# A change to a kernel

A Trainium2 kernel in raw Bass. Each change is traced through the code before it is run; then its result is given, and at the end why.

## The inputs

From the reference program:

~~~python
D_MODEL = 1024
BATCH = 1
SEQ = 512
DEPTH = 2
HEAD_DIM = 64
N_HEADS_TOTAL = D_MODEL // HEAD_DIM
N_HEADS_A = N_HEADS_TOTAL // 4
N_HEADS_B = N_HEADS_TOTAL // 4
N_HEADS_C = N_HEADS_TOTAL // 2
N_KV_C = N_HEADS_C // 4
N_IDX_HEADS = 4
IDX_DIM = HEAD_DIM
TOPK_MAX = 256
WINDOW = 128
BLOCK = 128
ROPE_THETA = 10000.0
NORM_EPS = 1e-6
MIX_WIDTH = N_HEADS_TOTAL * HEAD_DIM
D_FF = -(-8 * D_MODEL // (3 * 256)) * 256
_COLS = (N_HEADS_A * HEAD_DIM, HEAD_DIM, HEAD_DIM,
         N_IDX_HEADS * IDX_DIM, IDX_DIM, N_IDX_HEADS,
         N_HEADS_B * HEAD_DIM, N_HEADS_B * HEAD_DIM, N_HEADS_B * HEAD_DIM,
         N_HEADS_C * HEAD_DIM, N_KV_C * HEAD_DIM, N_KV_C * HEAD_DIM)
IN_COLS = sum(_COLS)
CHUNK = 64
Q_BLOCK = 128
RMS_EPS = 1e-6
SUBLN_EPS = 1e-5
D_MIX = D_MODEL
D_FF_2 = 4 * D_MODEL
DA_WIDTH = D_MIX // 4
DA_V = 64
DA_HEADS = DA_WIDTH // DA_V
DA_QK = DA_V // 2
MLA_WIDTH = D_MIX // 4
MLA_V = 64
MLA_HEADS = MLA_WIDTH // MLA_V
MLA_NOPE = 64
def setup_inputs(seed=0):
    out = dict(first_inputs(seed))
    for name, value in second_inputs(seed + 1).items():
        if name != "x":
            out[name + "_2"] = value
    return out
def setup_inputs(seed=0):
    import zlib
    import numpy as np
    out = dict(_drawn_inputs(seed))
    spreads = {}
    factors = {'ln1': 3.907,
     'ln2': 6.288,
     'qn_a': 8.0,
     'kn_a': 8.0,
     'qn_c': 8.0,
     'kn_c': 8.0,
     'sinks': 22.199,
     'g_out': 5.52,
     'norm_g_2': 16.191,
     'diff_lambda_2': 8.0,
     'diff_subln_g_2': 200.0,
     'mla_q_norm_g_2': 64.0,
     'mla_kv_norm_g_2': 60.127,
     'conv_b_2': 60.176,
     'ssm_norm_g_2': 64.0,
     'b_ada_2': 3.57,
     'a_log_2': 2.69,
     'd_skip_2': 64.0}
    for name, (base, spread) in spreads.items():
        noise = np.random.default_rng([zlib.crc32(name.encode()), seed]).standard_normal(out[name].shape)
        drawn = base * np.exp(spread * noise) if base else spread * noise
        out[name] = jnp.asarray(drawn.astype(out[name].dtype))
    for name, factor in factors.items():
        out[name] = (out[name] * factor).astype(out[name].dtype)
    return out
~~~

## The kernel

This version passes the check below. Parts that the changes do not touch are left out, as marked.

~~~python
import math
from contextlib import ExitStack
import numpy as np
import concourse.bass as bass
from concourse import mybir
F32 = mybir.dt.float32
I32 = mybir.dt.int32
ALU = mybir.AluOpType
ACT = mybir.ActivationFunctionType
AX = mybir.AxisListType
P = 128
SEQ = 512
D = 1024
DEPTH = 2
KT = D // P
QT = SEQ // P
HD = 64
# ... lines 18 to 58 left out
def constants():
    c = np.zeros((P, C_N), np.float32)
    i = np.arange(P)
    c[:, C_IDENT:C_IDENT + P] = np.eye(P)
# ... lines 63 to 66 left out
    c[:, C_STRICTNEG:C_STRICTNEG + P] = np.where(i[:, None] < i[None, :], 0, NEG)
    c[:, C_CAUSALNEG:C_CAUSALNEG + P] = np.where(i[None, :] <= i[:, None], 0, NEG)
    c[:, C_BAND:C_BAND + P] = np.where(i[None, :] > i[:, None], 0, NEG)
    c[:, C_BAND + P:C_BAND + 2 * P] = np.where(i[None, :] <= i[:, None], 0, NEG)
# ... lines 71 to 73 left out
    c[:, C_DELTA:C_DELTA + P] = np.eye(P)
    c[:, C_CHUNK + SEQ - P:C_CHUNK + SEQ] = np.where(i[None, :] // 64 <= i[:, None] // 64, 0, NEG)
    inv = (1.0 / (np.float32(10000.0) ** (np.arange(0, HD, 2, dtype=np.float32) / np.float32(HD)))).astype(np.float32)
    ang = np.arange(SEQ, dtype=np.float32)[None, :] * inv[i % 64 // 2][:, None]
    c[:, C_COS:C_COS + SEQ] = np.cos(ang)
    c[:, C_SIN:C_SIN + SEQ] = np.where(i[:, None] % 2 == 0, -np.sin(ang), np.sin(ang))
# ... lines 80 to 83 left out
    m[:, 8:12] = (i[:, None] // 32) == np.arange(4)[None, :]
# ... lines 85 to 87 left out
    m[:, 12] = np.where(i < HD, 1.0 / 16, 1.0)
    for l in range(DEPTH):
        m[:, 2 + l] = 0.8 - 0.6 * np.exp(-0.3 * l)
    inv2 = (1.0 / (np.float32(10000.0) ** (np.arange(0, 32, 2, dtype=np.float32) / np.float32(32)))).astype(np.float32)
    m[64:96, 4] = inv2[np.arange(32) % 16]
# ... lines 93 to 101 left out
    def after(self, l, k):
        return self.sem, l * self.per + (self.base + k)
# ... lines 104 to 120 left out
        b = group[t % len(group)]
        self.where[job] = (b, self.uses[b])
        self.uses[b] += 1
    def bank(self, l, job):
        return self.where[(l,) + job][0]
    def has(self, l, job):
        return (l,) + job in self.where
    def before(self, l, job):
        b, n = self.where[(l,) + job]
        return self.free[b], n
    def ready(self, l, job):
        b, n = self.where[(l,) + job]
        return self.full[b], n + 1
    def taken(self, l, job):
        b, n = self.where[(l,) + job]
        return self.free[b], n + 1
MAIN = (0, 1, 2, 3)
# ... lines 138 to 149 stand in the diff
GROUPS1 = [("c", 4 * kv, 4, i) for kv in range(2) for i in range(QT)]
GROUPS1 += [("a", 0, 4, 0), ("a", 0, 4, 1), ("a", 0, 2, 2), ("a", 2, 2, 2), ("a", 0, 2, 3), ("a", 2, 2, 3)]
NC1 = 2 * QT
def keys_of(group):
    kind, h, nh, i = group
    return list(range(max(i - 1, 0), i + 1)) if kind == "c" else list(range(i + 1))
def chunks_of(group):
    n = group[2] * len(keys_of(group))
    return [(0, min(n, 4))] + ([(4, n)] if n > 4 else [])
def woven(*streams):
    out = []
    for start, end, chunks in streams:
        for n, chunk_ in enumerate(chunks):
            out.append((start + (end - start) * (n + 0.5) / len(chunks), chunk_))
    return [st for _, chunk_ in sorted(out, key=lambda x: x[0]) for st in chunk_]
def group_slots(groups):
    out = []
    for j in range(len(groups) + 3):
        early, late = [], []
        if 0 <= j - 3 < len(groups):
            early.append(("on", groups[j - 3]))
        if j < len(groups):
            early.append(("sc", groups[j]))
        if 0 <= j - 2 < len(groups):
            late.append(("pv", groups[j - 2]))
        if 0 <= j - 1 < len(groups):
            late.append(("tp", groups[j - 1]))
        if 0 <= j - 3 < len(groups):
            late.append(("ot", groups[j - 3]))
        out += [early, late]
    return out
def stick_slots():
    out = []
    for s in range(4 + 4):
        slot = []
        if 0 <= s - 3 < 4:
            slot.append(("bon", s - 3))
        if 0 <= s - 2 < 4:
            slot.append(("bpv", s - 2))
        if s < 4:
            slot += [("bz", s, 0), ("bz", s, 1), ("bl", s)]
        if 0 <= s - 1 < 4:
            slot += [("br", s - 1, 0), ("br", s - 1, 1), ("be", s - 1)]
        if s < 4:
            slot.append(("bs", s))
        if s - 3 in (1, 3):
            slot.append(("bot", (s - 3) // 2))
        out += [[st] for st in slot]
    return out
# ... lines 199 to 231 left out
def ffn_steps(units, wide, when, after):
    o, turn, at = [], 0, None
    for t, u in enumerate(units):
        if when and t == when[-1] + 2:
            o.append(("mb", at))
# ... lines 237 to 239 left out
            o.append(("S",) + units[t + 2])
        if t in when:
            p = when.index(t)
            o += [("ma", 2 * p), ("ma", 2 * p + 1), ("mt", p)]
        if when and t == when[-1] + 1:
            at = 4 * ((turn + 1) % 2)
            o.append(("mm", at))
        if u[0] == "gu" and u[2] == wide - 1:
            o.append(("turn", u[1]))
        o += after(t)
    return o
def order1(l):
    if l == 0:
        o = [("nq",), ("mg", 0), ("ns", 0)]
        for s in range(1, MOD_FIRST):
            o += [("mg", s), ("mp", s - 1)]
        o += [("mp", MOD_FIRST - 1), ("prep",), ("nh", 0)]
    else:
# ... lines 258 to 292 stand in the diff
    for n in range(KT):
        o += [("wo", 1, n, 1), ("xq", n, 1)] + ([("xa", n - 1, 1)] if n > 1 else [])
        if n == 0:
            o += [("xa", KT - 1, 0)]
        if n == 1:
            o += [("ns", 1, 0), ("nh", 1, 0)]
    o += [("xa", KT - 1, 1), ("early",), ("ns", 1, 1), ("nh", 1, 1), ("tn",)]
    def between(t):
        u = FFN1[t - 1] if t else FFN1[0]
        o = [("xs", 2 * u[2]), ("xs", 2 * u[2] + 1)] if u[0] == "dn" and u[1] == 1 and u[3] == 1 else []
        return o + ([("angles",)] if (l, t) == (DEPTH - 1, len(FFN1) - 3) else [])
    o += ffn_steps(FFN1, 2, PIECE_AT1, between)
    o += [("xs", KT - 2), ("xs", KT - 1)]
    return o
# ... lines 307 to 313 stand in the diff
LAST1[slab_of(1, FFN1[1])] = product(FFN1[1], 2)
LAST1.update({("mod", s): ("mg", s) for s in range(MOD_SLABS) if not MOD_EARLY <= s < MOD_FIRST})
def plan_banks(layers, jobs_of, full, free, base):
    b = Banks(full, free, base)
    for l, steps in enumerate(layers):
        for st in steps:
            for job, group in jobs_of(st):
                b.add((l,) + job, group)
    return b
def unit_jobs(sets, u):
    n = sets.index(u[:3])
    b = 4 * (n % 2)
    return [(product(u, j), (b + j,)) for j in (range(4) if n > 1 else (1, 2))] if opens(u) else []
def early_jobs(sets):
    return [(product(u, j), (4 * n + j,)) for n, u in enumerate(sets[:2]) for j in (0, 3)]
def jobs1(st):
    kind = st[0]
    if kind == "unit":
# ... lines 332 to 334 left out
    if kind == "pj":
        return [(("proj", st[1]), PROJ)] if st[2] == 0 else []
    if kind == "projv":
        return [(st, PROJ)]
    if kind == "wo":
# ... lines 340 to 346 left out
    if kind == "idx":
# ... lines 348 to 352 left out
    if kind == "tp":
        return [(st + (j,), TURN[j:j + 1]) for j in range(len(chunks_of(GROUPS1[st[1]])))]
    if kind == "pss":
        return [(st, OUT)]
    if kind in ("ot", "bot"):
        return [(st, SMALL)]
    if kind in ("mg", "mp"):
# ... lines 360 to 410 left out
def tile2(n):
    return [[("proj", 3)]] if n == 3 else [[("pj", n, 0)], [("pj", n, 1)], [("pj", n, 2)], [("proj", n)]]
def order2(l):
# ... lines 414 to 417 left out
    o += [("projv", 0), ("projv", 1), ("projv", 2), ("projv", 3)]
    o += [st for c in tile2(5) for st in c] + [("conv", 5), ("dt",), ("silu", 0)]
    dense = [c for n in range(4) for c in tile2(n)]
    dense[8] += [("cqss",)]
    dense += [[("kvss",), ("kr",)]]
    dense += [c for n in range(10, 14) for c in tile2(n)]
    dense += [[("silu", 1)]] + [[("mq", h)] for h in range(4)] + [[("mk", h)] for h in range(4)]
    dense += [[("mqr", h)] for h in range(4)] + [[("mv", i)] for i in range(QT)]
# ... lines 426 to 436 left out
    o += woven((0.03, 1.1, dense), (0.1, 0.93, scans))
    slots = group_slots2(range(len(GROUPS2)))
    keys = [c for n in range(14, 18) for c in tile2(n)]
    o += woven((0.01, 1, keys), (-0.15, 0.53, [[("sz",)], [("sn", 0)], [("sn", 1)]]),
               (0.1, 1, [c for slot in slots[:NM2] for c in slot]))
    o += woven((0.25, 1, [[("wo", 0, n)] for n in range(KT)]), (-0.15, 1.07, [c for slot in slots[NM2:] for c in slot]))
    for n in range(KT):
        o += [("wo", 1, n, 0)] + ([("ys", 0, n - 1, 0)] if n else [])
    o += [("wo", 1, 0, 1), ("ys", 0, KT - 1, 0), ("wo", 1, 1, 1), ("ys", 0, 0, 1), ("post", 0, 0)]
    todo = [[("xu", k, 0), ("xq", k, 0)] for k in range(KT)]
    for n in range(2, KT):
        m = KT * (n - 1) // (KT - 2)
        o += [("wo", 1, n, 1), ("ys", 0, n - 1, 1)] + [st for c in todo[KT * (n - 2) // (KT - 2):m] for st in c]
# ... lines 450 to 452 left out
    def sums(t):
        u = FFN2[t - 1] if t else FFN2[0]
        return [(s, 1, n) for s in ("ys", "yg") for n in (2 * u[2], 2 * u[2] + 1)] if u[0] == "dn" and u[1] == 1 and u[3] == 1 else []
    o += ffn_steps(FFN2, 1, PIECE_AT2 if l < DEPTH - 1 else (), sums)
# ... lines 457 to 459 left out
SLABS2 = ([("xbc", 0), ("bv", 0), ("cq", 0), ("z", 0), ("mix", 0), ("aqk", 0)]
          + [("wo", s) for s in range(2)] + ffn_slabs(2))
LAST2 = {("xbc", 0): ("proj", 9), ("bv", 0): ("projv", 3), ("cq", 0): ("proj", 2), ("z", 0): ("proj", 13),
         ("mix", 0): ("mv", 3), ("aqk", 0): ("proj", 17)}
LAST2.update({("wo", 0): ("wo", 0, KT - 1), ("wo", 1): ("wo", 1, KT - 1, 1)})
LAST2.update({slab_of(2, u): product(u, 3) for u in FFN2 if closes(u)})
LAST2[slab_of(2, FFN2[1])] = product(FFN2[1], 2)
WIDTHS = {(1, "mod"): SLAB, (1, "qi"): SLAB, (1, "v"): KT * V_N, (1, "kq"): SLAB, (1, "qa"): SLAB, (1, "qb"): SLAB // 2,
          (1, "wo"): SLAB, (1, "gu"): SLAB, (2, "cq"): SLAB, (2, "bv"): KT * (P + 296), (2, "mix"): 1280,
          (2, "xbc"): SLAB, (2, "z"): SLAB, (2, "aqk"): SLAB, (2, "wo"): SLAB, (2, "gu"): SLAB}
# ... lines 470 to 473 left out
def jobs2(st):
    kind = st[0]
# ... lines 476 to 479 left out
    if kind == "pj":
        return [(("proj", st[1]), PROJ)] if st[2] == 0 else []
    if st == ("proj", 3) or kind in ("projv", "mq", "mk", "mv", "wo"):
        return [(st, PROJ)]
    if kind in ("xd", "G"):
# ... lines 485 to 487 left out
    if kind in ("cqss", "kvss", "kr", "mqr", "dtt"):
        return [(st, OUT + SMALL)]
    if kind in ("sn", "ot"):
# ... lines 491 to 499 left out
    if kind in ("ns", "post"):
# ... lines 501 to 514 left out
for _l in range(DEPTH):
    for _key in ([("mod", s) for s in range(MOD_EARLY)] if _l == 0 else []) + SLABS1:
        ALL_SLABS.append((1, _l) + _key)
        if _l == 0 and _key == ("qb", 0):
# ... lines 519 to 522 left out
class Slabs:
    def __init__(self, block, landed):
        self.landed, self.block = landed, block
        self.at = {key: (n % RING, 16 * (n // RING + 1)) for n, key in enumerate(ALL_SLABS)}
    def slot(self, l, key):
        return self.at[(self.block, l) + key][0]
    def ready(self, l, key):
        slot, count = self.at[(self.block, l) + key]
        return self.landed[slot], count
def build(nc, A, out):
    ctx = ExitStack()
    with ctx:
# ... lines 535 to 543 left out
        U = sb("U", [P, 32, SEQ])
        VT = sb("VT", [P, QT, 520])
        SPT = sb("SPT", [P, 6, SEQ])
# ... lines 547 to 595 left out
        def weights(blk, l, u, n):
# ... lines 597 to 608 left out
            sums = [quarters(SPT[:, 3 * (n % 2) + j, 0:P * kp], kp) for j in range(3)]
            return w[:, lo, left], w[:, hi, left], w[:, lo, right], w[:, hi, right], sums
# ... lines 611 to 671 left out
        keys_shared = [sem("keys_shared0"), sem("keys_shared1")]
# ... lines 673 to 681 left out
        s1 = dict(
            mod=sig("mod_ready", 1),
            sq=sig("norm_squares", 2 * KT), ha=sig("half_squares_added", 2 * (KT - 1)), rstd=sig("norm_rstd", 3), xn=sig("norm_scaled", 3 * KT),
            h=sig("h_ready", 3 * KT), psq=sig("head_squares", len(NORMED)),
            prs=sig("head_rstd", len(NORMED)), pn=sig("head_normed", len(NORMED)),
            rope=sig("roped", len(ROPED)),
            pa=sig("head_correction", len(NORMED)), pc=sig("roped_cos", len(ROPED)),
# ... lines 689 to 692 left out
            sc=sig("scores_masked", len(GROUPS1)), ex=sig("exp_done", len(GROUPS1)),
            uq=sig("out_squares", len(GROUPS1)), uv=sig("out_mean", len(GROUPS1)), ur=sig("out_rstd", len(GROUPS1)),
            un=sig("out_normed", len(GROUPS1)),
# ... lines 696 to 703 left out
        taken = sem("mod_taken")
# ... lines 705 to 709 left out
        bk1 = plan_banks(STEPS1, jobs1, full, free, [1] * 8)
# ... lines 711 to 731 left out
        def head_turned(l, n):
            k = roped_at[n]
            return halves_turned[k % 2], 32 * (l * (len(ROPED) // 2) + k // 2 + 1)
        def x_ready(l, k):
            return s2["x"].after(l, k + 1)
        normed_at = {n: k for k, n in enumerate(NORMED)}
        roped_at = {n: k for k, n in enumerate(ROPED)}
        pos_in = sem("pos_in")
        @block.sync
        def _(sp):
# ... lines 742 to 751 left out
            for n, (blk, l, kind, s) in enumerate(ALL_SLABS):
                if n >= RING:
                    b0, l0, k0, s0 = ALL_SLABS[n - RING]
                    sp.wait_ge(*(bk1 if b0 == 1 else bk2).ready(l0, (LAST1 if b0 == 1 else LAST2)[(k0, s0)]))
                w = width(blk, kind, s)
                sp.dma_start(slots[:, n % RING, 0:w], A["slabs"][n, :, 0:w]).then_inc(landed[n % RING], 16)
                if n == RING - 1:
                    for j in range(len(EARLY_SLABS)):
                        sp.dma_start(early_slab(j), A["slabs"][len(ALL_SLABS) + j, :, 0:SLAB]).then_inc(early_in[j], 16)
                if n == MOD_EARLY:
                    sp.dma_start(cst[:, 2 * P:C_MISC], A["consts"][:, 2 * P:C_MISC]).then_inc(tables_in, 16)
                if blk == 1:
                    for t in TURNED_BEHIND.get((kind, s), ()):
                        k = roped_at[t]
                        if t in NORMED:
                            sp.wait_ge(*s1["pn"].after(l, normed_at[t] + 1))
                        else:
                            sp.wait_ge(*bk1.taken(l, ("proj", t)))
                        if k >= 2:
# ... lines 771 to 778 stand in the diff
                                             PT[HD - HD * e:P - HD * e, t, :]).then_inc(keys_shared[SHARED.index(t)], 16)
                    for p in BEHIND1.get((kind, s), ()):
                        if p == 0:
                            sp.wait_ge(*bk1.ready(l, ("wo", 1, 0, 0)))
                        if p >= 2:
                            sp.wait_ge(*ma1.after(l, p - 1))
                        piece(l, p)
                elif l < DEPTH - 1:
                    for p in BEHIND2.get((kind, s), ()):
                        if p == 0:
                            sp.wait_ge(*bk2.ready(l, ("wo", 1, 0, 0)))
                        if p >= 2:
                            sp.wait_ge(*ma2.after(l, p - 1))
                        piece(DEPTH + l, p)
            for half in range(2):
                sp.wait_ge(out_ready[half], QT)
                sp.dma_start(out[0].rearrange("(t p) (a n) -> p t a n", p=P, a=2)[:, :, half, :],
                             U[:, 0:8, :].rearrange("p (t a) n -> p t a n", a=2)[:, :, half, :]).then_inc(out_done, 16)
            sp.wait_ge(out_done, 32)
        @block.gpsimd
        def _(pool):
# ... lines 800 to 806 left out
            def slab_sums(blk, l, n):
# ... lines 808 to 813 left out
                elif blk == 1:
                    pool.wait_ge(*bk1.ready(l, ("wo", 1, 0, 0)))
                else:
                    pool.wait_ge(*bk2.ready(l, ("wo", 1, 0, 0)))
# ... lines 818 to 826 left out
            for l in range(DEPTH):
                for st in STEPS1[l]:
# ... lines 829 to 831 left out
                    elif kind == "pss":
# ... lines 833 to 838 left out
                    elif kind == "rope":
# ... lines 840 to 890 left out
        def _(pe):
# ... lines 892 to 990 left out
            for l in range(DEPTH):
                for st in STEPS1[l]:
# ... lines 993 to 1036 left out
                            c = SIDES[st[2]]
                            pe.wait_ge(*s1["ha"].after(l, (KT - 1) * (st[2] + 1)))
                            mm = pe.matmul(dst[:, c], ones, XQ[:, 0, c], start=True, stop=True)
                        elif l:
                            mm = closing_sums(l - 1, dst)
                        else:
                            for k in range(KT):
                                pe.wait_ge(*first1.after(l, k + 1))
                                mm = pe.matmul(dst[:, :], ones, hT[:, k, :], start=(k == 0), stop=(k == KT - 1))
                        mm.then_inc(*done)
                    elif kind == "tables":
                        pe.wait_ge(tables_in, 16)
                    elif kind in ("pj", "proj"):
                        n = st[1]
                        part = st[2] if kind == "pj" else 3
                        name, col = SLAB_OF_TILE[n]
                        key = (name, 0)
                        b = bk1.bank(l, ("proj", n))
# ... lines 1055 to 1061 stand in the diff
                        if part == 3:
                            mm.then_inc(full[b], 1)
                    elif kind == "projv":
                        i = st[1]
                        pe.wait_ge(*sl1.ready(l, ("v", 0)))
                        w8 = ring[:, sl1.slot(l, ("v", 0)), 0:KT * V_N].rearrange("p (k n) -> p k n", k=KT)
                        gemm(dst[:, 0:V_N], lambda k: hT[:, k, P * i:P * i + P], lambda k: w8[:, k, 0:V_N],
                             KT).then_inc(*done)
                    elif kind == "pss":
                        pe.wait_ge(*s1["psq"].after(l, normed_at[st[1]] + 1))
                        pe.matmul(dst[:, :], bd64, sqb[:, normed_at[st[1]] % 2, :], start=True,
                                  stop=True).then_inc(*done)
                    elif kind == "idx":
                        _, i, hp = st
                        pe.wait_ge(*s1["rope"].after(l, roped_at[KI] + 1))
                        pe.wait_ge(keys_shared[0], 32 * (l + 1))
                        for j in range(2):
                            p = slice(HD * j, HD * j + HD)
                            b = bk1.bank(l, st + (("even", "odd")[j],))
                            pe.matmul(bank[b][:, 0:P * (i + 1)], PT[p, QI + hp, P * i:P * i + P],
                                      PT[p, KI + j, 0:P * (i + 1)], start=True, stop=True).then_inc(full[b], 1)
                    elif kind == "bz":
                        _, h, s = st
                        pe.wait_ge(*bk1.taken(l, ("proj", KB + h // 2)))
                        p = slice(HD * (h % 2), HD * (h % 2) + HD)
                        for kt in (2 * s, 2 * s + 1):
                            b = bk1.bank(l, st + (kt % 2 if s == 0 else 0,))
                            c = 256 if kt == 3 else 0
                            mm = pe.matmul(bank[b][:, c:c + SEQ - P * kt], PT[p, KB + h // 2, P * kt:P * kt + P],
                                           PT[p, QB + h // 2, P * kt:SEQ], start=True, stop=True)
                            if kt != 2:
                                mm.then_inc(full[b], 1)
                    elif kind == "br":
                        _, h, s = st
                        pe.wait_ge(*s1["bsp"].after(l, h + 1))
                        for kt in (2 * s, 2 * s + 1):
                            b = bk1.bank(l, st + (kt % 2 if s == 0 else 0,))
                            c = 256 if kt == 3 else 0
                            for j in range(kt, QT):
                                w = cst[:, C_TRI:C_TRI + P] if j == kt else ones
                                mm = pe.matmul(bank[b][:, c + P * (j - kt):c + SEQ - P * kt], w,
                                               SP[h % 2][:, tri[j]:tri[j + 1]], start=(j == kt), stop=(j == QT - 1))
                            if kt != 2:
                                mm.then_inc(full[b], 1)
# ... lines 1106 to 1112 stand in the diff
                                mm = pe.matmul(dst[:, HD * j:HD * j + HD], Z[h % 2][:, c:c + P],
                                               VT[:, kt, V_B + HD * h:V_B + HD * h + HD], start=(kt == 0), stop=(kt == j))
                        mm.then_inc(*done)
                    elif kind == "bot":
                        hp = st[1]
                        pe.wait_ge(*s1["bn"].after(l, 2 * hp + 2))
                        for i in range(QT):
                            mm = pe.transpose(dst[:, P * i:P * i + P], sqb[:, hp, P * i:P * i + P], ident)
                        mm.then_inc(*done)
                    elif kind == "sc":
                        g = st[1]
                        c, h0, nh, i = GROUPS1[g]
                        ks = keys_of(GROUPS1[g])
                        q, k, g4 = (QC, KC, h0 // 4) if c == "c" else (QA, KI, 1)
                        n = P * len(ks)
                        pe.wait_ge(*s1["rope"].after(l, 1 + max(roped_at[t] for t in (k, q + h0 // 2, q + (h0 + nh) // 2 - 1))))
                        pe.wait_ge(keys_shared[c == "c"], 32 * (l + 1))
                        for h in range(h0, h0 + nh):
                            p = slice(HD * (h % 2), HD * (h % 2) + HD)
                            b = bk1.bank(l, st + (("even", "odd")[h % 2],))
                            at = n * ((h - h0) // 2)
                            mm = pe.matmul(bank[b][:, at:at + n], PT[p, q + h // 2, P * i:P * i + P],
                                           PT[p, k + (g4 != h % 2), P * ks[0]:P * ks[-1] + P], start=True, stop=True)
                            if h >= h0 + nh - 2:
                                mm.then_inc(full[b], 1)
                    elif kind == "tp":
                        g = st[1]
                        c, h0, nh, i = GROUPS1[g]
                        nk = len(keys_of(GROUPS1[g]))
                        pe.wait_ge(*s1["ex"].after(l, g + 1))
                        for part, (a, z) in enumerate(chunks_of(GROUPS1[g])):
                            b = bk1.bank(l, st + (part,))
                            for m in range(a, z):
                                j, hh = m // nh, m % nh
                                mm = pe.transpose(bank[b][:, P * (m - a):P * (m - a) + P],
                                                  rowS[g % 2][:, P * (nk * hh + j):P * (nk * hh + j) + P], ident)
                            mm.then_inc(full[b], 1)
                    elif kind == "pv":
                        g = st[1]
# ... lines 1152 to 1158 stand in the diff
                            for j, kb in enumerate(ks):
                                m = j * nh + hh
                                mm = pe.matmul(dst[:, HD * hh:HD * hh + HD], rowT[g % 2][:, P * m:P * m + P],
                                               VT[:, kb, v:v + HD], start=(j == 0), stop=(j == len(ks) - 1))
                        mm.then_inc(*done)
                    elif kind == "ot":
                        g = st[1]
                        pe.wait_ge(*s1["un"].after(l, g + 1))
                        for t in range(GROUPS1[g][2] // 2):
                            mm = pe.transpose(dst[:, P * t:P * t + P], onat[g % 2][:, P * t:P * t + P], ident)
                        mm.then_inc(*done)
                    elif kind == "wo":
                        s, n = st[1:3]
                        if n == 0 and st[3:] != (1,):
                            for g in range(NC1) if s == 0 else range(NC1, len(GROUPS1)):
                                pe.wait_ge(*bk1.taken(l, ("ot", g)))
                            if s == 1:
                                pe.wait_ge(*bk1.taken(l, ("bot", 0)))
                                pe.wait_ge(*bk1.taken(l, ("bot", 1)))
                        pe.wait_ge(*sl1.ready(l, ("wo", s)))
                        w4 = ring[:, sl1.slot(l, ("wo", s)), :].rearrange("p (k n) -> p k n", k=4)
# ... lines 1180 to 1182 left out
            for l in range(DEPTH):
                for st in STEPS2[l]:
# ... lines 1185 to 1215 left out
                    elif st == ("proj", 3):
                        pe.wait_ge(*bk2.taken(l, ("projv", QT - 1)))
# ... lines 1218 to 1221 left out
                    elif kind in ("pj", "proj"):
# ... lines 1223 to 1229 left out
                        b = bk2.bank(l, ("proj", n))
# ... lines 1231 to 1237 left out
                    elif kind == "projv":
# ... lines 1239 to 1249 left out
                    elif kind in ("kr", "mqr"):
                        t = KR if kind == "kr" else MQ + st[1]
                        pe.wait_ge(*bk2.taken(l, ("proj", 3) if kind == "kr" else ("mq", st[1])))
# ... lines 1253 to 1280 left out
                    elif kind == "sc":
# ... lines 1282 to 1285 left out
                        if c == "m":
                            pe.wait_ge(*s2["mr"].after(l, 5))
                            pe.wait_ge(*bk2.taken(l, ("mk", 3)))
                            for hh in range(nh):
                                b = banks[hh % 2]
                                at = n * (hh // 2)
                                mm = pe.matmul(bank[b][:, at:at + n], U[0:96, MQ + h0 + hh, P * i:P * i + P],
# ... lines 1293 to 1295 left out
                        else:
                            pe.wait_ge(*bk2.taken(l, ("proj", 17)))
# ... lines 1298 to 1363 left out
                    elif kind == "wo":
# ... lines 1365 to 1370 left out
                        pe.wait_ge(*sl2.ready(l, ("wo", s)))
                        w4 = ring[:, sl2.slot(l, ("wo", s)), :].rearrange("p (k n) -> p k n", k=4)
# ... lines 1373 to 1395 left out
        def _(act):
# ... lines 1397 to 1407 left out
            for l in range(DEPTH):
# ... lines 1409 to 1411 left out
                for st in STEPS1[l]:
# ... lines 1413 to 1426 left out
                    elif kind == "xq":
                        _, k, s = st
                        act.wait_ge(*bk1.taken(l, ("wo", 1, k, s)))
# ... lines 1430 to 1442 left out
                    elif kind == "mg":
# ... lines 1444 to 1447 left out
                        if sl == MOD_FIRST:
                            act.wait_ge(*s1["rope"].after(l, len(ROPED)))
# ... lines 1450 to 1452 left out
                    elif kind == "proj":
                        n = st[1]
                        act.wait_ge(*bk1.ready(l, st))
                        if n in NORMED:
                            k = normed_at[n]
                            if k >= 2:
                                act.wait_ge(*bk1.ready(l, ("pss", NORMED[k - 2])))
                            act.activation(sqb[:, k % 2, :], src[:, :], ACT.Square).then_inc(*s1["psq"].up())
                        act.activation(PT[:, n, :], src[:, :], ACT.Copy,
                                       scale=cst[:, C_MISC + 12:C_MISC + 13] if n == KI else 1.0).then_inc(*freed)
                    elif kind == "projv":
                        act.wait_ge(*bk1.ready(l, st))
                        act.activation(VT[:, st[1], 0:V_N], src[:, 0:V_N], ACT.Copy).then_inc(*freed)
                    elif kind == "pss":
# ... lines 1467 to 1478 left out
                    elif kind == "idx":
                        _, i, hp = st
                        n = P * (i + 1)
                        if (i, hp) != (1, 0):
                            act.wait_ge(*s1["ru"].after(l, 2 * (i - 1) + hp - 1 if hp else 2 * (i - 1)) if 2 * (i - 1) + hp >= 2
                                        else s1["rl"].after(l, 1))
                        for j in range(2):
                            b = bk1.bank(l, st + (("even", "odd")[j],))
                            act.wait_ge(full[b], bk1.ready(l, st + (("even", "odd")[j],))[1])
                            act.activation(relu[:, 2 * hp + j, 0:n], bank[b][:, 0:n], ACT.Relu).then_inc(free[b], 1)
# ... lines 1489 to 1511 left out
                    elif kind == "bpv":
# ... lines 1513 to 1516 left out
                        else:
                            act.wait_ge(*s1["pn"].after(l, len(NORMED)))
                        at = sqb[:, h // 2, :].rearrange("p (j d) -> p j d", j=4)[:, :, HD * (h % 2):HD * (h % 2) + HD]
                        act.activation(at, src[:, 0:HALF].rearrange("p (j d) -> p j d", j=4), ACT.Copy).then_inc(*freed)
                        act.wait_ge(*bk1.taken(l, st))
                        act.activation(rb[:, h % 2, 0:HALF].rearrange("p (j d) -> p j d", j=4), at, ACT.Square).then_inc(
# ... lines 1523 to 1535 left out
                    elif kind == "sc":
                        g = st[1]
                        c, h0, nh, i = GROUPS1[g]
                        n = P * len(keys_of(GROUPS1[g]))
# ... lines 1540 to 1547 left out
                    elif kind == "tp":
# ... lines 1549 to 1551 left out
                        for part, (a, z) in enumerate(chunks_of(GROUPS1[g])):
# ... lines 1553 to 1556 left out
                    elif kind == "pv":
                        g = st[1]
                        n = HD * GROUPS1[g][2]
# ... lines 1560 to 1566 left out
                    elif kind == "on":
                        g = st[1]
                        nh = GROUPS1[g][2]
# ... lines 1570 to 1574 left out
                    elif kind == "ot":
                        g = st[1]
                        c, h0, nh, i = GROUPS1[g]
# ... lines 1578 to 1603 left out
            for l in range(DEPTH):
# ... lines 1605 to 1627 left out
                for st in STEPS2[l]:
# ... lines 1629 to 1640 left out
                    elif kind == "xq":
                        _, k, s = st
                        act.wait_ge(*s2["xh"].after(l, KT * s + k + 1))
                        act.wait_ge(*bk2.ready(l, ("wo", 1, KT - 1, s)))
# ... lines 1645 to 1657 left out
                    elif kind == "proj":
# ... lines 1659 to 1664 left out
                    elif kind == "projv":
# ... lines 1666 to 1690 left out
                    elif kind == "silu":
# ... lines 1692 to 1695 left out
                        else:
                            for t in range(4):
                                act.wait_ge(*bk2.taken(l, ("proj", 10 + t)))
# ... lines 1699 to 1776 left out
                    elif kind == "wo" and st[1] == 0:
# ... lines 1778 to 1818 left out
        def _(dve):
# ... lines 1820 to 1911 left out
            for l in range(DEPTH):
# ... lines 1913 to 1918 left out
                for st in STEPS1[l]:
# ... lines 1920 to 2016 left out
                    elif kind == "pss":
# ... lines 2018 to 2020 left out
                        g = {KI: V_KNA, QA: V_QNA, QA + 1: V_QNA, KC: V_KNC}.get(n, V_QNC)
                        p = slice(HD, P) if n == KI else slice(0, P)
                        t = PT[p, n, :]
                        link(dve.scalar_tensor_tensor(t, t, vec[p, g:g + 1], rb[p, k % 2, :], ALU.mult, ALU.mult))
                        dve.wait_ge(*s1["pa"].after(l, k + 1))
                        dve.scalar_tensor_tensor(t, nw[p, k % 2, :], 1.5, t, ALU.add, ALU.mult).then_inc(*s1["pn"].up())
                    elif kind == "rope":
                        n = st[1]
                        dve.wait_ge(*head_turned(l, n))
                        if roped_at[n]:
                            dve.wait_ge(*s1["rope"].after(l, roped_at[n]))
                        link(dve.tensor_tensor(tmp[:, 0, :], tab[:, roped_at[n] % 2, :], cst[:, C_SIN:C_SIN + SEQ],
                                               ALU.mult))
                        dve.wait_ge(*s1["pc"].after(l, roped_at[n] + 1))
                        dve.tensor_tensor(PT[:, n, :], PT[:, n, :], tmp[:, 0, :], ALU.add).then_inc(
                            *s1["rope"].up())
                    elif kind == "idx":
# ... lines 2038 to 2046 stand in the diff
                            w = VT[:, i, V_WI + 2 * hp + j:V_WI + 2 * hp + j + 1]
                            if hp == j == 0:
                                link(dve.tensor_scalar(to, r, w, None, ALU.mult))
                            else:
                                link(dve.scalar_tensor_tensor(to, r, w, to, ALU.mult, ALU.add))
                        dve.sem_inc(*s1["ru"].up())
                        if hp == 1:
                            d = sel[:, i, P * i:P * i + P]
                            link(dve.tensor_tensor(d, d, cst[:, C_CAUSALNEG:C_CAUSALNEG + P], ALU.add))
                    elif kind == "topk":
                        i = st[1]
                        s = sel[:, i, 0:P * (i + 1)]
                        link(dve.max(m8[:, :], s))
                        link(dve.match_replace(s, m8[:, :], s, TAKEN))
                    elif kind == "seldone":
                        s = sel[:, st[1], 0:P * (st[1] + 1)]
                        link(dve.tensor_scalar(s, s, 0.99 * TAKEN, NEG, ALU.is_gt, ALU.mult))
# ... lines 2064 to 2097 left out
                    elif kind == "bon":
# ... lines 2099 to 2102 left out
                        at = sqb[:, h // 2, :].rearrange("p (j d) -> p j d", j=4)[:, :, HD * (h % 2):HD * (h % 2) + HD]
                        dve.tensor_tensor(at, at, sb_[:, 4:8].unsqueeze(2).broadcast_to([P, 4, HD]), ALU.mult).then_inc(
                            *s1["bn"].up())
                    elif kind == "sc":
                        g = st[1]
                        c, h0, nh, i = GROUPS1[g]
                        n = P * len(keys_of(GROUPS1[g]))
# ... lines 2110 to 2114 left out
                        if g >= 2:
                            for part in range(len(chunks_of(GROUPS1[g - 2]))):
                                dve.wait_ge(*bk1.ready(l, ("tp", g - 2, part)))
                        for hh in range(nh):
                            job = st + (("even", "odd")[hh % 2],)
                            b = bk1.bank(l, job)
                            at = n * (hh // 2)
                            if hh < 2:
                                dve.wait_ge(*bk1.ready(l, job))
                            ins = dve.tensor_tensor_reduce(rowS[g % 2][:, n * hh:n * hh + n], bank[b][:, at:at + n], mask, 1.0,
# ... lines 2125 to 2135 left out
                    elif kind == "pv":
                        g = st[1]
                        c, h0, nh, i = GROUPS1[g]
# ... lines 2139 to 2148 left out
                    elif kind == "on":
                        g = st[1]
                        nh = GROUPS1[g][2]
# ... lines 2152 to 2157 left out
                    elif kind == "wo":
# ... lines 2159 to 2166 left out
            for l in range(DEPTH):
# ... lines 2168 to 2170 left out
                for st in STEPS2[l]:
# ... lines 2172 to 2252 left out
                    elif kind == "dt":
                        for i in range(QT):
                            dve.wait_ge(*bk2.taken(l, ("projv", i)))
# ... lines 2256 to 2269 left out
                    elif kind == "conv":
                        t = st[1]
                        dve.wait_ge(*bk2.taken(l, ("proj", t if t >= 4 else t + 6)))
# ... lines 2273 to 2282 left out
                    elif kind == "sc":
# ... lines 2284 to 2291 left out
                        if c == "m":
                            for hh in range(nh):
                                job = st + (("even", "odd")[hh % 2],)
                                b = bk2.bank(l, job)
                                at = n * (hh // 2)
                                if hh < 2:
                                    dve.wait_ge(*bk2.ready(l, job))
                                ins = dve.tensor_tensor_reduce(rowS[g % 2][:, n * hh:n * hh + n], bank[b][:, at:at + n],
# ... lines 2300 to 2363 left out
                    elif kind == "wo" and st[1] == 1:
# ... lines 2365 to 2367 left out
                        dve.wait_ge(*bk2.taken(l, ("wo", 0, n)))
# ... lines 2369 to 2426 left out
                b = 2 * i + 1
                dve.wait_ge(full[b], final[b] + 1)
                dve.tensor_copy(U[:, b, :], bank[b][:, :]).then_inc(out_ready[1], 1)
        for x in [*s1.values(), *s2.values()]:
            x.check(DEPTH)
def tiled(w):
    return np.ascontiguousarray(w.reshape(w.shape[0] // P, P, w.shape[1]).transpose(1, 0, 2)).reshape(P, -1)
def down_slab(w, pairs, m):
    rows = [2 * p for p in pairs] + [2 * p + 1 for p in pairs]
    w = w[:, 256 * m:256 * m + 256].reshape(-1, P, 256)[rows]
    return np.ascontiguousarray(w.transpose(1, 0, 2)).reshape(P, -1)
def slab(inputs, blk, l, kind, s):
    def cols(name, *spans):
        return tiled(np.concatenate([inputs[name][l][:, a:b] for a, b in spans], axis=1))
    if kind == "mod":
        return tiled(inputs["w_mod"][l][:, 512 * s:512 * s + 512])
    def heads(w):
# ... lines 2444 to 2459 stand in the diff
            both = np.concatenate([inputs["w_gate"][l][:, 256 * s:256 * s + 256], inputs["w_up"][l][:, 256 * s:256 * s + 256]],
                                  axis=1)
            return tiled(both)
        return down_slab(inputs["w_down"][l], HALF1[s[0]], s[1])
    if kind == "cq":
        return cols("w_in_2", (768, 1152), (2336, 2464))
    if kind == "bv":
        return np.concatenate([cols("w_in_2", (2208, 2336)), cols("w_in_2", (512, 768), (2464, 2472), (1152, 1184))], axis=1)
    if kind == "mix":
        return np.concatenate([cols("w_uq_2", (0, 384)), cols("w_ukv_2", (0, 512))], axis=1)
    if kind == "xbc":
        return cols("w_in_2", (1696, 2208))
    if kind == "z":
        return cols("w_in_2", (1184, 1696))
    if kind == "aqk":
        return cols("w_in_2", (0, 512))
    if kind == "wo":
        return tiled(inputs["w_out_2"][l][512 - 512 * s:1024 - 512 * s])
    if kind == "gu":
        return cols("w_up_2", (512 * s, 512 * s + 512))
    return down_slab(inputs["w_down_2"][l], HALF2[s[0]], s[1])
def small_vectors(inputs):
    def by_part(v):
        return v.reshape(-1, P).T
    out = np.zeros((P, S_N), np.float32)
# ... lines 2485 to 2489 left out
    for l in range(DEPTH):
# ... lines 2491 to 2510 left out
        v[:, W_LI] = 0.8 - 0.6 * np.exp(-0.3 * l)
        v[:, W_LAM:W_LAM + 128] = inputs["diff_lambda_2"][l].reshape(1, 128)
    return out
def kernel(**inputs):
    import concourse.bacc as bacc
    from concourse.bass_utils import run_bass_kernel_spmd
    inputs = {name: np.asarray(value) for name, value in inputs.items()}
    slabs = np.zeros((len(ALL_SLABS) + len(EARLY_SLABS), P, SLOT), np.float32)
    for n, (blk, l, kind, s) in enumerate(ALL_SLABS + EARLY_SLABS):
        slabs[n, :, 0:width(blk, kind, s)] = slab(inputs, blk, l, kind, s)
    later = [inputs["w_mod"][1], inputs["w_ada_2"][0], inputs["w_ada_2"][1]]
    pieces = np.stack([np.stack([tiled(w[:, PIECE * p:PIECE * p + PIECE]) for p in range(PIECES)]) for w in later])
    arrays = {"in_x": np.ascontiguousarray(inputs["x"]), "in_slabs": slabs, "in_mod_pieces": pieces,
              "in_small": small_vectors(inputs), "in_consts": constants(),
              "in_positions_2": np.ascontiguousarray(inputs["positions_2"])}
# ... lines 2526 to 2531 left out
~~~

## The check

Each version is built for the chip and then run in the instruction-level simulator with its race detector on. The run must end, and the outputs must be finite and agree with the reference within bounds. A version can fail by a data race, a semaphore race, a deadlock, NaN or inf, wrong values, a read of memory that it has not written, or a refusal by the build. The simulator fills memory that was never written with NaN and refuses most reads of bytes that still belong to an earlier tile. The race detector takes semaphore waits and drains, with what follows from them, as order. Queue order serves between TensorE's matmuls and transposes, except in the row-tile case below; on another engine it does not order a compute instruction's write after an earlier compute instruction's read, whatever the distance. It also counts as data races, when nothing orders them, two engines on one PSUM bank and 32-partition quadrant, reads included; two matmuls from different row tiles of one tiling mode into one bank and quadrant; and two Pool instructions in which different Q7 cores both read or both write the same 16 partitions, the cores being counted from each operand's start partition. A wait on an engine's compute instruction covers its earlier compute instructions. Most reads of SBUF or PSUM bytes last written under another tensor's name are refused, padding included.

## Change 1, to the kernel above

~~~diff
--- before.py
+++ after.py
@@ -138,12 +138,13 @@
 SIDE = (4, 5, 6, 7)
 PROJ, ROWS, TURN, OUT, SMALL = (0, 1), (2, 3), (4, 5), (6,), (7,)
 QI, KI, KA, QA, QB, KB, KC, QC = 0, 2, 3, 4, 6, 8, 10, 12
-TILES1 = (0, 1, 2, 10, 12, 13, 14, 15, 4, 5, 6, 7, 8, 9)
+TILES1 = (2, 0, 1, 10, 12, 13, 14, 15, 4, 5, 6, 7, 8, 9)
+V_ORDER = (1, 2, 3, 0)
 NT1 = len(TILES1)
 ROPED = [n for n in TILES1 if n not in (6, 7, 8, 9)]
 NORMED = [n for n in ROPED if n > 1]
 SHARED = (KI, KC)
-TURNED_BEHIND = {("v", 0): ROPED[:2], ("kq", 0): ROPED[2:3], ("qa", 0): ROPED[3:6], ("qb", 0): ROPED[6:]}
+TURNED_BEHIND = {("v", 0): ROPED[:3], ("kq", 0): ROPED[3:4], ("qa", 0): ROPED[4:7], ("qb", 0): ROPED[7:]}
 PAIRED = [i // 2 + HD // 2 * (i % 2) for i in range(HD)]
 SLAB_OF_TILE = {n: (("qi", "kq", "qa", "qb")[k // 4], k % 4) for k, n in enumerate(TILES1)}
 V_A, V_WI, V_B, V_C, V_N = 0, 64, 68, 324, 452
@@ -258,35 +259,36 @@
         o = [("prep",), ("ns", 0), ("nh", 0)]
     rounds = [[("topk", i, r)] for i in range(1, QT) for r in range(TOPK // 8)]
     def tile(m):
-        sums = [("pss", TILES1[m - 1])] if 0 <= m - 1 < NT1 and TILES1[m - 1] in NORMED else []
+        sums = [("pss", TILES1[m - 1])] if 0 <= m - 1 < NT1 and TILES1[m - 1] in NORMED and m != 4 else []
         rope = [("rope", TILES1[m - 2])] if 0 <= m - 2 < NT1 and TILES1[m - 2] in ROPED and m != 4 else []
         if m >= NT1:
             return [sums + rope]
         n = TILES1[m]
         return [[("pj", n, 0)], [("pj", n, 1)] + sums, [("pj", n, 2)], [("proj", n)] + rope]
-    for m in range(6):
-        if (l, m) == (0, 2):
+    for m in range(4):
+        if (l, m) == (0, 1):
             o.append(("tables",))
         o += [st for part in tile(m) for st in part]
-        if m == 3:
-            o += [("rope", KI)] + [("projv", i) for i in range(QT)]
-        if m >= 3:
-            o += [("idx", m - 2, hp) for hp in range(2)]
-        if m >= 4:
-            o += [st for chunk_ in rounds[:8] for st in chunk_]
-            rounds = rounds[8:]
+        if m == 2:
+            o += [("projv", V_ORDER[0])]
+    o += [("rope", TILES1[2])]
+    for i in range(1, QT):
+        o += [("idx", i, hp) for hp in range(2)] + [("projv", V_ORDER[i])]
+        o += [st for chunk_ in rounds[3 * i - 3:3 * i] for st in chunk_]
+        if i == 1:
+            o += [("pss", KC)]
+    rounds = rounds[9:] + [[("seldone", i)] for i in range(1, QT)]
     dense = []
-    for m in range(6, NT1 + 2):
+    for m in range(4, NT1 + 2):
         dense += tile(m)
-    o += woven((-0.03, 0.92, dense), (0.37, 1.01, group_slots(range(NC1))),
-               (0, 1.15, rounds + [[("seldone", i)] for i in range(1, QT)]))
     mods = []
     if l == 0:
         for s in range(MOD_FIRST, MOD_SLABS):
             mods += [[("mg", s)], [("mp", s)]]
         mods.append([("modb",)])
-    o += woven((0, 0.96, stick_slots()), (0.08, 0.95, group_slots(range(NC1, len(GROUPS1)))),
-               (0, 0.55, mods), (0.55 if l == 0 else 0.1, 1, [[("wo", 0, n)] for n in range(KT)]))
+    o += woven((-0.01, 0.48, dense), (0.155, 0.93, group_slots(range(len(GROUPS1)))), (0, 0.155, rounds[:16]),
+               (0.155, 0.49, rounds[16:]), (0.5, 0.96, stick_slots()), (0.45, 0.74, mods),
+               (0.72 if l == 0 else 0.64, 1, [[("wo", 0, n)] for n in range(KT)]))
     for n in range(KT):
         o += [("wo", 1, n, 0), ("xq", n, 0)] + ([("xa", n - 1, 0)] if n > 1 else [])
     o += [("S",) + FFN1[0], ("S",) + FFN1[1]]
@@ -307,7 +309,7 @@
 STEPS1 = [order1(l) for l in range(DEPTH)]
 SLABS1 = ([("qi", 0), ("v", 0), ("kq", 0), ("qa", 0), ("qb", 0)]
           + [("wo", s) for s in range(2)] + ffn_slabs(1))
-LAST1 = {("qi", 0): ("proj", 10), ("v", 0): ("projv", 3), ("kq", 0): ("proj", 15), ("qa", 0): ("proj", 7),
+LAST1 = {("qi", 0): ("proj", 10), ("v", 0): ("projv", V_ORDER[-1]), ("kq", 0): ("proj", 15), ("qa", 0): ("proj", 7),
          ("qb", 0): ("proj", 9)}
 LAST1.update({("wo", 0): ("wo", 0, KT - 1), ("wo", 1): ("wo", 1, KT - 1, 1)})
 LAST1.update({slab_of(1, u): product(u, 3) for u in FFN1 if closes(u)})
@@ -771,8 +773,8 @@
                             sp.wait_ge(*s1["rope"].after(l, k - 1))
                         for e in range(2):
                             sp.dma_start(tab[e:P:2, k % 2, :], PT[1 - e:P:2, t, :]).then_inc(halves_turned[k % 2], 16)
-                        if k in (roped_at[KI], roped_at[KC] + 1):
-                            t = SHARED[k != roped_at[KI]]
+                        if k in (roped_at[KI] + 1, roped_at[KC] + 1):
+                            t = SHARED[k != roped_at[KI] + 1]
                             sp.wait_ge(*s1["rope"].after(l, roped_at[t] + 1))
                             for e in range(2):
                                 sp.dma_start(PT[HD * e:HD * e + HD, t + 1, :],
@@ -1055,7 +1057,7 @@
                         pe.wait_ge(*sl1.ready(l, key))
                         w8 = quarters(ring[:, sl1.slot(l, key), 0:WIDTHS[(1, name)]], KT)
                         for k in (2 * part, 2 * part + 1):
-                            if n == 0:
+                            if n == TILES1[0]:
                                 pe.wait_ge(*s1["h"].after(l, k + 1))
                             mm = pe.matmul(bank[b][:, :], w8[:, k, P * col:P * col + P], hT[:, k, :], start=(k == 0),
                                            stop=(k == KT - 1))
@@ -1106,7 +1108,7 @@
                     elif kind == "bpv":
                         h = st[1]
                         pe.wait_ge(*s1["ba"].after(l, h + 1))
-                        pe.wait_ge(*bk1.taken(l, ("projv", QT - 1)))
+                        pe.wait_ge(*bk1.taken(l, ("projv", V_ORDER[-1])))
                         for j in range(QT):
                             for kt in range(j + 1):
                                 c = tri[kt] + P * (j - kt)
@@ -1152,7 +1154,7 @@
                         c, h0, nh, i = GROUPS1[g]
                         ks = keys_of(GROUPS1[g])
                         v = V_C + HD * (h0 // 4) if c == "c" else V_A
-                        pe.wait_ge(*bk1.taken(l, ("projv", QT - 1)))
+                        pe.wait_ge(*bk1.taken(l, ("projv", V_ORDER[-1])))
                         for part in range(len(chunks_of(GROUPS1[g]))):
                             pe.wait_ge(*bk1.taken(l, ("tp", g, part)))
                         for hh in range(nh):
@@ -2038,9 +2040,8 @@
                         _, i, hp = st
                         n = P * (i + 1)
                         dve.wait_ge(*s1["rl"].after(l, 2 * (i - 1) + hp + 1))
-                        if i == 1 and hp == 0:
-                            for j in range(QT):
-                                dve.wait_ge(*bk1.taken(l, ("projv", j)))
+                        if hp == 0:
+                            dve.wait_ge(*bk1.taken(l, ("projv", i)))
                         to = sel[:, i, 0:n]
                         for j in range(2):
                             r = relu[:, 2 * hp + j, 0:n]
@@ -2444,16 +2445,16 @@
         return w.reshape(w.shape[0], -1, HD)[:, :, PAIRED].reshape(w.shape)
     if blk == 1:
         w = inputs["w_in"][l]
-        if kind == "qi":
-            return tiled(heads(np.concatenate([w[:, 384:704], w[:, 256:320], w[:, 1988:2116]], axis=1)))
+        def tile_columns(n):
+            at = {0: 384, 1: 512, 2: 640, 4: 0, 5: 128, 6: 708, 7: 836, 8: 964, 9: 1092, 10: 1988,
+                  12: 1476, 13: 1604, 14: 1732, 15: 1860}[n]
+            if n == KI:
+                return heads(np.concatenate([w[:, at:at + HD], w[:, 256:320]], axis=1))
+            return heads(w[:, at:at + P]) if n in ROPED else w[:, at:at + P]
+        if kind in ("qi", "kq", "qa", "qb"):
+            return tiled(np.concatenate([tile_columns(n) for n in TILES1 if SLAB_OF_TILE[n][0] == kind], axis=1))
         if kind == "v":
             return cols("w_in", (320, 384), (704, 708), (1220, 1476), (2116, 2244))
-        if kind == "kq":
-            return tiled(heads(w[:, 1476:1988]))
-        if kind == "qa":
-            return tiled(np.concatenate([heads(w[:, 0:256]), w[:, 708:964]], axis=1))
-        if kind == "qb":
-            return cols("w_in", (964, 1220))
         if kind == "wo":
             return tiled(inputs["w_o"][l][512 - 512 * s:1024 - 512 * s])
         if kind == "gu":
~~~

### Trace

**Step 1. The diff, hunk by hunk.**
- Tile tables: TILES1 becomes 2, 0, 1, 10, ...; V_ORDER is new; TURNED_BEHIND shifts by one tile. This touches the `rope` counts, `tab` slots and `halves_turned`.
- `order1`: step order of `pj/proj`, `projv`, `idx`, `topk`, `pss`, `rope`; one big weave of dense, groups, sticks, mods and `wo`.
- LAST1: release of slab `v` by `("projv", 0)`.
- SP: the key-half copy of KI moves to k = 1.
- PE: the `h` wait moves to tile TILES1[0]; `bpv` and `pv` wait for `projv` V_ORDER[-1].
- DVE `idx`: waits only for `projv` i.
- Host `slab`: columns built from `tile_columns`.

**Step 2. Derived tables.** ROPED = [2, 0, 1, 10, 12, 13, 14, 15, 4, 5], so roped_at is 2→0, 0→1, 1→2, 10→3, 12→4, 13→5. NORMED = [2, 10, 12, 13, 14, 15, 4, 5], unchanged. Slabs: qi holds 2, 0, 1, 10; kq 12 to 15; qa 4 to 7; qb 8, 9. LAST1 for qi is `proj 10`, still its last tile; kq 15, qa 7 and qb 9 also agree.

**Step 3. Host columns.** Do they match? Tile 2 is columns 640:704 with 256:320, and the old qi slab had 384:704 then 256:320, then 1988:2116. Tiles 0 and 1 are 384 and 512, tile 10 is 1988. Tiles 12 to 15 start at 1476, 1604, 1732, 1860, the old 1476:1988. Tiles 6 and 7 are unpermuted at 708 and 836, and 8, 9 at 964, 1092. Same data.

**Step 4. First steps of a layer.** m=0 gives tile 2. m=1 gives `tables` (l=0), tile 0 and `pss 2`. m=2 gives tile 1, `rope 2`, then `projv 1`. m=3 gives tile 10 with `rope 0`. Then come `rope 1` and `idx 1 0`, `idx 1 1`, `projv 2`, three topk, `pss 10`, and so on. The tables DMA goes out at n == MOD_EARLY, with slab qi, ahead of v's turned copies. `rope 2` reads C_SIN after `pn`, which follows `pss 2` on PE, behind the tables wait. Ordered.

**Step 5. SP.** Behind v: k=0 waits `pn` 1 and copies to tab slot 0. k=1 waits `proj 0` taken and copies to tab slot 1, then `k in (1, 4)` gives t = SHARED[0] = KI, waits rope 1 and copies the halves. k=2 waits `proj 1` taken and rope 1. All of these need only slabs qi and v, so kq is not held back by itself. At k=4, t = KC and the wait is for rope 4, which is tile 10. Correct.

**Step 6. `projv` and DVE `idx`.** `projv 1` comes before `idx 1`, `projv 2` before `idx 2`, `projv 3` before `idx 3`. `dve.wait_ge(*bk1.taken(l, ("projv", i)))` covers VT[:, i]. In `pv` and `bpv`, `projv 0` is the last one ACT evacuates, and a wait on it covers the earlier ACT instructions. Closed.

**Step 7. PE `idx`.** What orders its operands? It reads `PT[p, QI + hp, ...]`, that is tile 0 or 1, and `PT[p, KI + j, ...]`. Its waits are
`pe.wait_ge(*s1["rope"].after(l, roped_at[KI] + 1))` and `pe.wait_ge(keys_shared[0], 32 * (l + 1))`.
In the passing code roped_at[KI] was 2, so the first wait was for three ropes: tiles 0, 1 and 2. Now roped_at[KI] is 0 and the wait is for one rope, tile 2 only. DVE writes tile 0 with `dve.tensor_tensor(PT[:, n, :], PT[:, n, :], tmp[:, 0, :], ALU.add)` as rope 2, and tile 1 as rope 3.

**Step 8. Could another edge cover ropes 2 and 3?** keys_shared[0] comes from the SP copy at k=1, which stands behind `pn` 1, `proj 0` taken and rope 1. SP's own next rope wait, at k=2, is again rope 1. PE's steps before `idx 1 0` are proj 10, whose banks are freed by ACT for earlier proj or projv jobs, all before `rope 0` in the step list. No bank job stands between `rope 0` or `rope 1` and `idx 1 0`, so a bank wait taken from an earlier job cannot carry them. The hidden start of the PE loop can wait on banks, but the printed `before` names only such earlier jobs. PE's read of tile 0 and DVE's rope write of tile 0 are therefore unordered, and tile 1 likewise for hp = 1. The architecture overview in the Trainium skill says that engines run in parallel and meet only through semaphores, so DVE's later ropes are not implied by its first. This is a data race on PT in SBUF, on every schedule.

**Step 9. Big weave: are all waits on earlier steps?** Dense holds m = 4 to 15: 40 + 2 = 42 chunks. `rope 13` is in chunk 15 (m=7): -0.01 + 0.49·15.5/42 = 0.1708. Group slots number 34, and slot 0 with `sc 0` stands at 0.155 + 0.775·0.5/34 = 0.1664. Group 0 is ("c", 0, 4, 0), so PE waits for max(roped_at 10, 12, 13) + 1 = 6 ropes. DVE meets `sc 0` before `rope 13` and waits there on `bk1.ready(l, job)`, which PE gives only after six ropes. That is a cycle: DVE waits for PE's scores and PE for DVE's sixth rope. The run would hang here, but later than `idx 1 0`.

**Step 10. Rest of the weave.** `proj 9` is at -0.01 + 0.49·39.5/42 = 0.4508. mods start from 0.45, and the first chunk's centre lies beyond that by a margin that depends on the hidden MOD_FIRST; with eight slabs it is 0.4585, after `proj 9`. `ot 7` stands at 0.155 + 0.775·21.5/34 = 0.645, before the first `wo 0` at 0.6625 (l=1) or 0.7375 (l=0). Topk of tile i follows `idx i`; `seldone` ends by 0.49, ahead of the first a group at 0.531. No further fault.

**Step 11. Weighing.** Two faults stand. The missing wait for ropes 2 and 3 in PE `idx` is a race on PT tiles 0 and 1 in layer 0, and the `sc 0` cycle is a deadlock afterwards. The race is met first in program and in time: `idx 1 0` executes well before `sc 0`, and no timing orders it. The forecast is that the race detector reports PE's read of PT against DVE's rope write; if it reported only at the end, the hang would show instead.

Verdict before the run: it fails with a data race (chance of passing: 2 in 100).

### Result

The version failed with a data race.

~~~text
RaceCondition: Single-core race (core 0)
READ(U) without proper synchronization with prior op WRITE(U) which is DVE instruction #38, but this READ is only synchronized with DVE instructions through #36.
Prior Instruction I-14967 : DVE TensorTensor wait:S[roped_cos]>=2 out=[dt.float32@U_set:[[16384, 128], [1, 512]]] in=[dt.float32@U_set:[[16384, 128], [1, 512]], dt.float32@tmp_set:[[1024, 128], [1, 512]]] op=AluOpType.add  update:S[roped]++1
Current Instruction I-2447 :  PE Matmult wait:S[keys_shared0]>=32 out=[dt.float32@bank2_set:[[512, 128], [1, 256]]] in=[dt.float32@U_set+1024:[[16384, 64], [1, 256]], dt.float32@U_set+128:[[16384, 64], [1, 128]]] start_tensor_calc=True stop_tensor_calc=True tile_size=(64, 128) tile_position=(0, 0)  update:S[bank_full2]++1
~~~

## Trying a fix

Steps 7 and 8 found this race: PE's Matmult read of PT inside U waits only for `keys_shared0>=32` and rope 1, while DVE #38 is rope 2, beyond #36. Each `idx` needs its query tile's rope. Step 9's `sc 0` cycle also needs a later group start.

~~~diff
--- before.py
+++ after.py
@@ -287,5 +287,5 @@
             mods += [[("mg", s)], [("mp", s)]]
         mods.append([("modb",)])
-    o += woven((-0.01, 0.48, dense), (0.155, 0.93, group_slots(range(len(GROUPS1)))), (0, 0.155, rounds[:16]),
+    o += woven((-0.01, 0.48, dense), (0.165, 0.93, group_slots(range(len(GROUPS1)))), (0, 0.155, rounds[:16]),
                (0.155, 0.49, rounds[16:]), (0.5, 0.96, stick_slots()), (0.45, 0.74, mods),
                (0.72 if l == 0 else 0.64, 1, [[("wo", 0, n)] for n in range(KT)]))
@@ -1076,5 +1076,5 @@
                     elif kind == "idx":
                         _, i, hp = st
-                        pe.wait_ge(*s1["rope"].after(l, roped_at[KI] + 1))
+                        pe.wait_ge(*s1["rope"].after(l, 1 + max(roped_at[KI], roped_at[QI + hp])))
                         pe.wait_ge(keys_shared[0], 32 * (l + 1))
                         for j in range(2):
~~~

`idx` now waits for rope 2 at hp 0 and rope 3 at hp 1, both earlier steps. `sc 0` moves to 0.165 + 0.765·0.5/34 = 0.1763, behind `rope 13` at 0.1708; `ot 7` at 0.6488 stays ahead of `wo 0` at 0.6625. The risk left is a bank or buffer order in left-out lines that the new weave disturbs, so a pass is likely but not sure. Chance of passing: 77 in 100.

The patched version passed the check.

The pass bears out that both edits together suffice. Neither was run alone, so the hang of step 9 and the need for the later group start are counted, not shown, and the patched version was not run on a chip. The patch cures the race: `idx` at hp 0 waits for two ropes and at hp 1 for three, no more than its operands need. The groups start a little later in the weave; `sc 0` follows `rope 13` by 0.0054 of it.

## Why change 1 failed

The rule comes from the overview page of the Trainium skill: engines run in parallel, and only a semaphore wait orders PE's read after DVE's write.

Before the change KI was roped third, so the count taken from `roped_at[KI]` also covered tiles 0 and 1. The second rule is that an in-order engine must not meet a consumer's step ahead of the step that its producer waits for.

A chip would be harmed too: the matmul could read unrotated or partly rotated queries and select wrong keys.

The trace in hindsight. The forecast was right, by the right cause. Step 7 decided it, with step 8 ruling out SP and the banks; the message names the tile 0 pair and settles that one. The tile 1 half was not reported. Step 9's second fault recounts correctly: 42 dense chunks put `rope 13` at 0.1708, 34 group slots put `sc 0` at 0.1664, and PE needs six ropes there. That hang was not run. The patched version does not have it: with `(0.165, 0.93, ...)`, `sc 0` stands at 0.1763, after `rope 13`. Step 8's bank argument leaned on left-out lines, and step 10's 0.4585 rested on a guessed slab count.

To carry over. When a change reorders the tiles behind a counting semaphore, recompute every wait that indexes one tile but reads several, and check that its count still reaches the last tile read. In a woven step list, also compare the positions of each new consumer and of the last producer it waits for.
